# A change to a kernel

A Trainium2 kernel in raw Bass. Each change is traced through the code before it is run; then its result is given, and at the end why.

## The inputs

From the reference program:

~~~python
D_MODEL = 1024
BATCH = 1
SEQ = 256
DEPTH = 2
DEC_BATCH = 8
DEC_SEQ = 4
PAST_LEN = 1024
PAGE_SIZE = 128
N_MIXERS = 2
N_CHUNK_LAYERS = (DEPTH + 1) // 2
N_ATTN_LAYERS = DEPTH // 2
CHUNK = 128
CHUNK_WIDTH = D_MODEL
CHUNK_GROUPS = 4
CHUNK_GROUP_DIM = CHUNK_WIDTH // CHUNK_GROUPS
HEAD_DIM = 128
N_HEADS = D_MODEL // HEAD_DIM
N_KV_HEADS = N_HEADS // 2
KV_GROUP = N_HEADS // N_KV_HEADS
ROT_DIM = HEAD_DIM // 4
ROPE_THETA = 500000.0
MOBA_BLOCK = 256
MOBA_TOP_K = 3
Q_BLOCK = 8
N_EXPERT_GROUPS = 4
EXPERTS_PER_GROUP = 4
N_EXPERTS = N_EXPERT_GROUPS * EXPERTS_PER_GROUP
TOP_K_IN_GROUP = 2
D_EXPERT = D_MODEL // 4
NORM_EPS = 1e-6
NEG_INF = -1e30
kernel_name = 'hybrid_chunkmlp_moba_hmoe_step'
~~~

The reference program's inputs, by name, type and shape:

~~~text
x_prompt: float32 [1, 256, 1024]
x_sample: float32 [8, 4, 1024]
cache_k: float32 [1, 80, 128, 4, 128]
cache_v: float32 [1, 80, 128, 4, 128]
page_table: int32 [8, 8]
norm1: float32 [2, 1024]
norm2: float32 [2, 1024]
a_w_in: float32 [1, 1024, 2048]
a_g_v: float32 [1, 1024]
a_w_s: float32 [1, 4, 128, 128]
a_b_s: float32 [1, 4, 128]
a_w_out: float32 [1, 1024, 1024]
b_w_qkv: float32 [1, 1024, 2048]
b_q_norm: float32 [1, 128]
b_k_norm: float32 [1, 128]
b_w_o: float32 [1, 1024, 1024]
moe_w_group: float32 [2, 1024, 4]
moe_b_group: float32 [2, 4]
moe_w_router: float32 [2, 1024, 16]
moe_b_router: float32 [2, 16]
moe_w_gate: float32 [2, 16, 1024, 256]
moe_w_up: float32 [2, 16, 1024, 256]
moe_w_down: float32 [2, 16, 256, 1024]
~~~

## The kernel

This version passes the check below. Parts that the changes do not touch are left out, as marked.

~~~python
from contextlib import ExitStack
import concourse.bass as bass
# ... lines 3 to 8 stand in the diff
P = 128
EPS = 1e-6
NEG = -1e30
KV = 4
G = 2
NH = KV * G
ROT = 32
THETA = 500000.0
# ... lines 17 to 27 stand in the diff
class Chain:
    def __init__(self, eng, sem, base=0):
        self.eng, self.sem, self.base, self.n = eng, sem, base, 0
    def link(self, ins):
        self.n += 1
        ins.then_inc(self.sem, 1)
        self.eng.wait_ge(self.sem, self.base + self.n)
def hybrid_step(nc, t, o):
    D = t["x_prompt"].shape[2]
    TP = t["x_prompt"].shape[1]
    NB, TS = t["x_sample"].shape[0:2]
    TSA = NB * TS
    T = TP + TSA
    DEPTH = t["norm1"].shape[0]
    KT = D // P
    CH = TP // P
    NT = CH + 1
    NPAGE = t["page_table"].shape[1]
    NPOOL = t["cache_k"].shape[1]
    ROWK = KV * P
    NE = t["moe_w_gate"].shape[1]
    EF = t["moe_w_gate"].shape[3]
    FB = EF // P
    SCALE = float(P) ** -0.5
    NG = NB // GRP
    QC = NH * TS
    BLK = NPAGE * P // MOBA_BLOCK
    EP = 4
    R5 = EP + NE
    NR = NT * R5 // EP
# ... lines 58 to 60 left out
    tok = [(c * P, P) for c in range(CH)] + [(TP, TSA)]
    cols, NCONST = const_columns(T, TSA, TS)
    with ExitStack() as ctx:
        def sb(name, shape, dt=F32):
            return ctx.enter_context(nc.sbuf_tensor(name, shape, dt))
        def sem(name):
            return ctx.enter_context(nc.semaphore(name))
        PS = ctx.enter_context(nc.psum_tensor("PS", [P, 8, 512], F32))
        half_a = sb("half_a", [P, KT * D])
        half_b = sb("half_b", [P, KT * D])
        w_a = half_a[:, :].rearrange("p (k n) -> p k n", k=KT)
# ... lines 72 to 79 stand in the diff
        zT = sb("zT", [P, 2 * KT, T])
        tokbuf = sb("tokbuf", [P, NT, D])
        sq = sb("sq", [P, KT, T])
        cst = sb("cst", [P, NCONST])
        ones = sb("ones", [P, P])
# ... lines 85 to 98 left out
        lg = sb("lg", [P, NR, EP])
# ... lines 100 to 103 left out
        ex = sb("ex", [P, NR, EP])
        wsel = sb("wsel", [P, NR, EP])
        s_all = sb("s_all", [P, NR])
# ... lines 107 to 114 stand in the diff
        SnT = sb("SnT", [TSA, P])
        PnT = sb("PnT", [TSA, P])
        Sn = sb("Sn", [P, TSA])
        Pn = sb("Pn", [P, TSA])
# ... lines 119 to 124 left out
        cprod = shared[0:ROT, 0:2 * T].rearrange("p (s n) -> p s n", s=2)
        sprod = shared[0:ROT, 2 * T:4 * T].rearrange("p (s n) -> p s n", s=2)
# ... lines 127 to 134 stand in the diff
        ident = cst[:, cols["ident"]]
        keep_upper = cst[:, cols["keep_upper"]]
        causal_neg = cst[:, cols["causal_neg"]]
        cosT = cst[0:ROT, cols["cos"]]
        sinT = cst[0:ROT, cols["sin"]]
        rotate = cst[0:ROT, cols["rotate"]]
        own_causal = cst[0:TSA, cols["own_causal"]]
        own_neg = cst[:, cols["own_neg"]]
# ... lines 143 to 165 stand in the diff
                eng.wait_ge(S["xt_sb"], k + 1)
            elif n == 1:
                eng.wait_ge(S["z_sb"], k + 1)
# ... lines 169 to 175 stand in the diff
        NU = len(units)
        block = ctx.enter_context(nc.Block())
        @block.sync
        def _(sp):
            def load(dst, src, s):
                sp.dma_start(dst, src).then_inc(s, 16)
            def hold(s, value):
                sp.wait_ge(s, value)
                sp.sem_inc(S["held"], 1)
# ... lines 185 to 200 left out
            for l in range(DEPTH):
                load(w_route[:, l, :, 0:EP], t["moe_w_group"][l].rearrange("(k p) n -> p k n", p=P), S["small_in"])
                load(w_route[:, l, :, EP:R5], t["moe_w_router"][l].rearrange("(k p) n -> p k n", p=P), S["small_in"])
                load(b_route[:, l, 0:EP], t["moe_b_group"][l:l + 1, :], S["small_in"])
# ... lines 205 to 219 stand in the diff
            load(w_a, t["a_w_out"][0].rearrange("(k p) n -> p k n", p=P), S["w_out_in"])
            w_qkv = t["b_w_qkv"][0].rearrange("(k p) n -> p k n", p=P)
            sp.wait_ge(S["z"], 2 * KT)
            load(w_b, w_qkv[:, :, 0:D], S["w_q_in"])
            sp.wait_ge(S["vtok_sb"], 2 * NT)
            sp.dma_start(o["chunk"].rearrange("l b t d -> (l b t) d"), tokbuf[0:TSA, CH, :]).then_inc(S["chunk_out"], 16)
            sp.wait_ge(S["proj"], KT)
# ... lines 227 to 234 stand in the diff
                sp.dma_start(o[rows].rearrange("l a (c p) h d -> p (l a c) (h d)", p=P), src[:, 0:CH, :]).then_inc(S["rows_out"], 16)
            for rows, src in (("ks", ktok), ("vs", vrow)):
                sp.dma_start(o[rows].rearrange("l b t h d -> (l b t) (h d)"), src[0:TSA, CH, :]).then_inc(S["rows_out"], 16)
            sp.wait_ge(S["pages_in"], 16)
            sp.wait_ge(S["qkv"], 2 * KT)
# ... lines 240 to 245 left out
            with sp.Fori(0, NG) as g:
# ... lines 247 to 249 left out
                for bb in range(GRP):
                    hold(S["pv"], 1 + g * GRP + (bb - 1 if bb >= 2 else 0))
                    sequence(g * GRP + bb, v_pages[:, bb % 2], cv, s_v[bb % 2])
# ... lines 253 to 260 stand in the diff
            sp.wait_ge(S["chunk_out"], 16)
        @block.gpsimd
# ... lines 263 to 272 stand in the diff
                    pool.wait_ge(S["roped"], h - 1)
                pool.tensor_tensor(cprod[:, h % 2, :], zT[0:ROT, h, :], cosT, ALU.mult).then_inc(S["rcos"], 1)
# ... lines 275 to 280 stand in the diff
                for k in range(KT):
                    source_ready(act, n, k)
                    act.activation(sq[:, k, :], NORMS[n][0][:, k, :], ACT.Square).then_inc(S["squared"], 1)
            def root(n):
                act.wait_ge(S["meansq"], n + 1)
                act.activation(std[:, 0, :], PS[:, 7, 0:T], ACT.Sqrt, bias=eps[:, :]).then_inc(S["rooted"], 1)
# ... lines 287 to 299 stand in the diff
            for j in range(2 * KT):
                act.wait_ge(S["z"], j + 1)
                act.activation(zT[:, (j + KT) % (2 * KT), :], PS[:, j % 4, 0:T], ACT.Gelu_apprx_tanh).then_inc(S["z_sb"], 1)
                if j == KT - 1:
                    squares(1)
                if j == KT + 1:
# ... lines 306 to 311 stand in the diff
            root(3)
            for i in range(LH + 1):
                if i < LH:
# ... lines 315 to 317 left out
                    act.activation(sq[:, i % KT, :], zT[:, i, :], ACT.Square).then_inc(S["hsq"], 1)
# ... lines 319 to 325 left out
            for i in range(2 * NT):
                _, n = tok[i % NT]
# ... lines 328 to 344 left out
            with act.Fori(0, NG) as g:
# ... lines 346 to 350 left out
                for k in range(BLK):
                    w = slice(k * MOBA_BLOCK, (k + 1) * MOBA_BLOCK)
                    scores = PS[:, 6:8, :].rearrange("p a n -> p (a n)")
                    act.activation(Pd[:, w], scores[:, w], ACT.Exp, bias=dst[:, 16 + k:17 + k], scale=SCALE,
                                   accum_out=dst[:, 24 + k:25 + k]).then_inc(S["dexp"], 1)
                act.activation(Pn[:, :], Sn[:, :], ACT.Exp, bias=dst[:, 15:16], scale=SCALE,
                               accum_out=dst[:, 28:29]).then_inc(S["dexp"], 1)
                act.wait_ge(S["dpt"], g + 1)
# ... lines 359 to 371 stand in the diff
            def norm(n):
                src, col, dest = NORMS[n]
# ... lines 374 to 395 left out
            def route(l):
                link = chain.link
# ... lines 398 to 414 left out
                all5 = s_all[:, :].rearrange("p (c r) -> p c r", c=NT)
                rank5 = rank[:, :, :].rearrange("p (c r) n -> p c r n", c=NT)
                wsel5 = wsel[:, :, :].rearrange("p (c r) n -> p c r n", c=NT)
# ... lines 418 to 445 stand in the diff
                                PS[:, 2 + bb % 2, 0:NPAGE * QC].rearrange("p (j c) -> p j c", j=NPAGE)).then_inc(S["st_sb"], 1)
            dve.wait_ge(S["prep"], 1)
            dve.tensor_copy(gains[:, :], PS[:, 6, 0:5 * KT + 2]).then_inc(S["prep_sb"], 1)
            for k in range(KT):
                dve.wait_ge(S["xt"], k + 1)
                dve.tensor_copy(xT[:, k, :], PS[:, k % 4, 0:T]).then_inc(S["xt_sb"], 1)
# ... lines 452 to 462 left out
            for i in range(2 * NT):
                _, n = tok[i // 2]
# ... lines 465 to 467 left out
            for j in range(KT):
                dve.wait_ge(S["mixed"], j + 1)
                dve.tensor_tensor(uT[:, j, :], PS[:, j % 4, 0:T], uT[:, j, :], ALU.mult).then_inc(S["gated"], 1)
            project(0)
            dve.wait_ge(S["res"], KT)
# ... lines 473 to 479 stand in the diff
                    dve.wait_ge(S["qkv"], i + 1)
                    dve.tensor_copy(zT[:, i, :], PS[:, i % 4, 0:T]).then_inc(S["qkv_sb"], 1)
                h = i - 2
                if 0 <= h < LH:
                    col = 5 * KT + h // NH
# ... lines 485 to 515 left out
            with dve.Fori(0, NG) as g:
# ... lines 517 to 520 left out
                    dve.tensor_copy(kts[:, 0, :], PS[:, 0, :]).then_inc(S["kt_dve"], 1)
# ... lines 522 to 550 left out
                dve.tensor_copy(PnT[:, :], PS[0:TSA, 4, 0:P]).then_inc(S["dpt_dve"], 1)
                dve.wait_ge(S["pv"], 1 + (g + 1) * GRP)
                dve.tensor_copy(hT[:, :, bass.ds(TP + g * TG, TG)].rearrange("p h (b t) -> p h b t", b=GRP),
                                PS[:, 5, 0:P].rearrange("p (b h t) -> p h b t", b=GRP, h=NH)).then_inc(S["pv_sb"], 1)
            project(KT)
            dve.wait_ge(S["res"], 2 * KT)
# ... lines 557 to 562 stand in the diff
                for k in range(KT):
                    pe.wait_ge(S["squared"], n * KT + k + 1)
                    mm = pe.matmul(PS[:, 7, 0:T], mean_d[:, :], sq[:, k, :], start=(k == 0), stop=(k == KT - 1))
                mm.then_inc(S["meansq"], 1)
            def tiles(bank, w, col, src, s, ready=None):
                for k in range(KT):
                    if ready is not None:
                        pe.wait_ge(*ready(k))
                    mm = pe.matmul(PS[:, bank, 0:T], w[:, k, col:col + P], src[:, k, :], start=(k == 0), stop=(k == KT - 1))
# ... lines 572 to 577 left out
            def route(l):
                pe.wait_ge(S["normed"], ((2, 4)[l] + 1) * KT)
                for c, (at, n) in enumerate(tok):
                    out = PS[0:n, 6, c * R5:(c + 1) * R5]
                    pe.matmul(out, ones[0:1, 0:n], b_route[:, l, :], start=True, stop=False)
# ... lines 583 to 617 stand in the diff
                if k >= 4:
                    pe.wait_ge(S["xt_sb"], k - 3)
                for c, (at, n) in enumerate(tok):
                    mm = pe.transpose(PS[:, k % 4, at:at + n], tokbuf[0:n, c, k * P:(k + 1) * P], ident[0:n, 0:n])
                mm.then_inc(S["xt"], 1)
# ... lines 623 to 625 left out
            for j in range(4):
                mm = pe.transpose(PS[:, 5, j * P:(j + 1) * P], ws_in[:, j, :], ident)
# ... lines 628 to 643 left out
            for i in range(2 * NT):
                at, n = tok[i // 2]
                if i >= 2:
                    pe.wait_ge(S["vtok_sb"], i - 1)
                for j in range(4):
                    mm = pe.transpose(PS[0:n, 4 + i % 2, j * P:(j + 1) * P], vT[:, (i % 2) * 4 + j, at:at + n], ident)
# ... lines 650 to 652 left out
            for j in range(KT):
# ... lines 654 to 657 left out
                for c, (at, n) in enumerate(tok):
                    w = wsT[:, q, :] if c < CH else wsS[:, q, :]
                    mm = pe.matmul(PS[:, j % 4, at:at + n], tokbuf[0:n, c, j * P:(j + 1) * P], w,
                                   start=False, stop=True, skip_group_check=True)
                mm.then_inc(S["mixed"], 1)
            pe.wait_ge(S["w_out_in"], 16)
# ... lines 664 to 671 stand in the diff
                if i == KT:
                    pe.wait_ge(S["w_kv_in"], 16)
# ... lines 674 to 691 left out
            for i in range(2 * NT):
                at, n = tok[i % NT]
# ... lines 694 to 728 left out
            with pe.Fori(0, NG) as g:
# ... lines 730 to 760 left out
                for j in range(NPAGE):
                    mm = pe.transpose(PS[:, 6 + j // 4, (j % 4) * P:(j % 4 + 1) * P], ST[:, j, :], ident)
# ... lines 763 to 770 left out
                for bb in range(GRP):
                    pe.wait_ge(s_v[bb % 2], 16 * NPAGE * (2 * g + bb // 2 + 1))
                    for a in range(KV):
                        at = bb * QC + a * G * TS
# ... lines 775 to 778 left out
                        mm = pe.matmul(out, vrow[0:TSA, CH, a * P:(a + 1) * P], PnT[:, at:at + G * TS], start=False, stop=True)
                    mm.then_inc(S["pv"], 1)
            pe.wait_ge(S["pv_sb"], 1 + NG)
            pe.wait_ge(S["w_o_in"], 16)
# ... lines 783 to 798 stand in the diff
def constants(TP, NB, TS, past):
    import numpy as np
    TSA = NB * TS
    T = TP + TSA
    cols, n = const_columns(T, TSA, TS)
    c = np.zeros((P, n), np.float32)
    row, col = np.arange(P)[:, None], np.arange(P)[None, :]
# ... lines 806 to 808 left out
    half = ROT // 2
# ... lines 810 to 812 left out
    c[0:ROT, cols["cos"]] = np.tile(np.cos(ang), (2, 1))
    c[0:ROT, cols["sin"]] = np.tile(np.sin(ang), (2, 1))
# ... lines 815 to 822 left out
    for g in range(NB // GRP):
        b, s = GRP * g + row // (NH * TS), row % TS
        masks.append(np.where((q // TS == b) & (q % TS <= s), 0.0, NEG))
    c[:, cols["own_neg"]] = np.concatenate(masks, 1)
    j, i = np.arange(16) // 4, np.arange(16) % 4
# ... lines 828 to 833 stand in the diff
    import concourse.bacc as bacc
# ... lines 835 to 839 left out
    _, TP, D = inputs["x_prompt"].shape
    NB, TS, _ = inputs["x_sample"].shape
# ... lines 842 to 852 left out
~~~

## The check

Each version is built for the chip and then run in the instruction-level simulator with its race detector on. The run must end, and the outputs must be finite and agree with the reference within bounds. A version can fail by a data race, a semaphore race, a deadlock, NaN or inf, wrong values, a read of memory that it has not written, or a refusal by the build. The simulator fills memory that was never written with NaN and refuses most reads of bytes that still belong to an earlier tile.

## Change 1, to the kernel above

~~~diff
--- before.py
+++ after.py
@@ -3,6 +3,7 @@
 from concourse import mybir
 F32 = mybir.dt.float32
 I32 = mybir.dt.int32
+BF16 = mybir.dt.bfloat16
 ALU = mybir.AluOpType
 ACT = mybir.ActivationFunctionType
 AX = mybir.AxisListType
@@ -17,11 +18,15 @@
 TOP_BLOCKS = 3
 MOBA_BLOCK = 256
 GRP = 4
+SLOT = 64
+HALF = 512
 def const_columns(T, TSA, TS):
     at, out = 0, {}
     for name, n in (("ident", P), ("keep_upper", P), ("causal_neg", P), ("cos", T), ("sin", T),
                     ("rotate", ROT), ("own_causal", TSA), ("own_neg", TSA * TSA // (GRP * TS)),
-                    ("earlier", 16), ("later", 16), ("spread", TSA)):
+                    ("earlier", 16), ("later", 16), ("spread", TSA), ("before", P), ("limits", 4),
+                    ("expert_tri", 256), ("expert_slot", 16), ("extra_slot", 16), ("extra_items", 10),
+                    ("evens", 5), ("first_items", 16), ("lanes", 2 * P), ("halves", 2), ("marks", 18)):
         out[name] = slice(at, at + n)
         at += n
     return out, at
@@ -72,8 +77,7 @@
         w_b = half_b[:, :].rearrange("p (k n) -> p k n", k=KT)
         k_pages = half_a[:, :].rearrange("p (s j n) -> p s j n", s=2, j=NPAGE)
         v_pages = half_b[:, :].rearrange("p (s j n) -> p s j n", s=2, j=NPAGE)
-        ew_gate = [sb(f"ew_gate{u}", [P, KT, EF]) for u in range(2)]
-        ew_up = [sb(f"ew_up{u}", [P, KT, EF]) for u in range(2)]
+        ew_in = [sb(f"ew_in{u}", [P, KT, 2, EF]) for u in range(2)]
         ew_down = [sb(f"ew_down{u}", [P, FB, D]) for u in range(2)]
         xT = sb("xT", [P, KT, T])
         hT = sb("hT", [P, KT, T])
@@ -107,8 +111,35 @@
         s_two = sb("s_two", [P, NR])
         fac = sb("fac", [P, NT, EP])
         gates = sb("gates", [P, NT, NE])
-        gatesT = sb("gatesT", [NE, T])
-        gsel = sb("gsel", [NE, 2, T])
+        group_on = sb("group_on", [P, NT, EP])
+        chosen = sb("chosen", [P, NT, 2, NE])
+        chosen_any = sb("chosen_any", [P, NT, NE])
+        pick = sb("pick", [P, NT, 2, NE])
+        place = sb("place", [P, NT, NE])
+        past_slot = sb("past_slot", [P, NT, NE])
+        over = sb("over", [P, NE, 4])
+        extra = sb("extra", [P, NE])
+        tri = sb("tri", [P, NE * NE])
+        extra_at = sb("extra_at", [P, NE])
+        extra_off = sb("extra_off", [P, NE])
+        slots = sb("slots", [P, NT, 2])
+        gate2 = sb("gate2", [P, NT, 2])
+        gate_rest = sb("gate_rest", [P, NT, 2])
+        marks = sb("marks", [P, NT, 2, 6], BF16)
+        lanes = sb("lanes", [P, 2 * P], BF16)
+        late = tri[0:1, 0:10 * NE].rearrange("p (i e) -> p i e", i=10)
+        late_n = sb("late_n", [1, 10])
+        pairs_f = sb("pairs_f", [1, 8])
+        items = sb("items", [1, NE + 10], I32)
+        pairs = sb("pairs", [1, 1], I32)
+        table = sb("table", [P, 2, 6])
+        tok_off = sb("tok_off", [P, 4])
+        row_idx = sb("row_idx", [P, 2], I32)
+        next_out = sb("next_out", [P, 2], I32)
+        next_gate = sb("next_gate", [P, 2])
+        out_idx = [sb(f"out_idx{u}", [P, 1], I32) for u in range(2)]
+        in_idx = [sb(f"in_idx{u}", [P, 1], I32) for u in range(2)]
+        slot_gate = sb("slot_gate", [P, 2])
         qs = sb("qs", [P, NB * QC])
         stat = sb("stat", [P, 4, 2 * NH])
         dst = sb("dst", [P, 64])
@@ -127,8 +158,18 @@
         sq_flat = sq[:, :, :].rearrange("p k n -> p (k n)")
         ST = sq_flat[:, 0:NPAGE * P].rearrange("p (j c) -> p j c", j=NPAGE)
         Pd = sq_flat[:, NPAGE * P:2 * NPAGE * P]
-        silu = zT[:, 0:FB, :]
-        hid = zT[:, FB:2 * FB, :]
+        z_flat = zT[:, :, :].rearrange("p k n -> p (k n)")
+        x_slots = z_flat[:, 0:1024].rearrange("p (u n) -> p u n", u=2)
+        x_slotsT = z_flat[:, 1024:2048].rearrange("p (u j h n) -> p u j h n", u=2, j=4, h=2)
+        y_slots = z_flat[:, 2048:3072].rearrange("p (u n) -> p u n", u=2)
+        silu = z_flat[0:SLOT, 3072:3072 + EF]
+        hid = z_flat[0:SLOT, 3328:3328 + EF]
+        hidT = z_flat[:, 3584:3584 + FB * SLOT].rearrange("p (f n) -> p f n", f=FB)
+        hot = z_flat[:, 3712:3712 + 6 * P].bitcast(BF16).rearrange("p (c k n) -> p c k n", c=NT, k=2)
+        y_second = z_flat[:, 0:NT * D].rearrange("p (c n) -> p c n", c=NT)
+        x_rows = half_b[:, 0:NT * D].rearrange("p (c n) -> p c n", c=NT)
+        h_dram = nc.dram_tensor("h_rows", [T, D], F32, kind="Internal").ap()
+        y_dram = [nc.dram_tensor(f"y_rows{l}", [T, 2, D], F32, kind="Internal").ap() for l in range(DEPTH)]
         ktok = tokbuf[:, :, 0:ROWK]
         vrow = tokbuf[:, :, ROWK:2 * ROWK]
         uT, vT = zT[:, 0:KT, :], zT[:, KT:2 * KT, :]
@@ -143,23 +184,30 @@
         earlier = cst[:, cols["earlier"]]
         later = cst[:, cols["later"]]
         spread = cst[0:TS, cols["spread"]]
+        before = cst[:, cols["before"]]
+        limits = cst[:, cols["limits"]]
+        expert_tri = cst[:, cols["expert_tri"]]
+        expert_slot = cst[:, cols["expert_slot"]]
+        extra_slot = cst[:, cols["extra_slot"]]
+        halves = cst[:, cols["halves"]]
         names = """x_in const_in small_in pages_in w_v_in w_u_in w_out_in w_q_in w_kv_in w_o_in
             fill prep prep_sb xt xt_sb squared meansq rooted recip normed
             z z_sb vtok vtok_sb mixed gated proj res chunk_out
-            logits shifted exped routed gT gT_sb gsel_sb gb gu silued upped hid_sb down added dve_step
+            logits shifted exped picked counted sent hrows hrows_sb h_out yback_in ysum yt added dve_step
+            xrows xrows_sb hrows_t
             qkv qkv_sb hsq hms hroot hrec hnormed rot rcos rsin roped kvt kvt_sb rows_out gathered
             ps pneg pexp pnorm pt pt_sb po po_sb
             kt kt_dve kt_act sc st_sb sn sn_sb snr S_up dstep dbias dexp dnorm dpt dpt_act dpt_dve pv pv_sb
-            y y_sb y_out held""".split()
+            y_sum y_out held pe_held pool_held""".split()
         S = {n: sem("s_" + n) for n in names}
-        FROM_ONE = "upped hid_sb added kt sc kt_dve kt_act st_sb pv pv_sb".split()
-        s_eg = [sem(f"s_eg{u}") for u in range(2)]
-        s_eu = [sem(f"s_eu{u}") for u in range(2)]
-        s_ed = [sem(f"s_ed{u}") for u in range(2)]
+        FROM_ONE = "kt sc kt_dve kt_act st_sb pv pv_sb".split()
+        E = [{n: sem(f"e{l}_{n}") for n in """step slid planned xt xt_sb gu silued hid ht ht_sb dn y_sb hot tab idx out
+              in0 in1 w0 w1 wd0 wd1 sc0 sc1""".split()} for l in range(DEPTH)]
+        AHEAD = {"xt_sb": 2, "hid": 2, "ht_sb": 2, "y_sb": 2}
         s_k = [sem(f"s_k{u}") for u in range(2)]
         s_v = [sem(f"s_v{u}") for u in range(2)]
         NORMS = [(xT, 0, hT), (vT, 4 * KT, vT), (xT, 2 * KT, hT), (xT, KT, hT), (xT, 3 * KT, hT)]
-        ADDS = KT * NE
+        ISTEPS = 4
         DSTEPS = 12
         def source_ready(eng, n, k):
             if n == 0:
@@ -169,7 +217,7 @@
             elif n == 2:
                 eng.wait_ge(S["res"], k + 1)
             elif n == 3:
-                eng.wait_ge(S["added"], 1 + ADDS - KT + k + 1)
+                eng.wait_ge(S["added"], k + 1)
             else:
                 eng.wait_ge(S["res"], KT + k + 1)
         units = [(h, c) for h in range(NH) for c in range(CH)]
@@ -205,15 +253,27 @@
                 load(b_route[:, l, EP:R5], t["moe_b_router"][l:l + 1, :], S["small_in"])
             load(pages[:, :], t["page_table"].rearrange("b (a n) -> a (b n)", a=1), S["pages_in"])
             def expert(l, e, u):
-                for dst, name, s in ((ew_gate, "moe_w_gate", s_eg), (ew_up, "moe_w_up", s_eu), (ew_down, "moe_w_down", s_ed)):
-                    load(dst[u][:, :, :], t[name][l, bass.ds(e, 1)].rearrange("a (k p) n -> p (a k) n", p=P), s[u])
+                for f, name in enumerate(("moe_w_gate", "moe_w_up")):
+                    load(ew_in[u][:, :, f, :], t[name][l, bass.ds(e, 1)].rearrange("a (k p) n -> p (a k) n", p=P), E[l][f"w{u}"])
+                load(ew_down[u][:, :, :], t["moe_w_down"][l, bass.ds(e, 1)].rearrange("a (k p) n -> p (a k) n", p=P), E[l][f"wd{u}"])
             def experts(l):
-                with sp.Fori(0, NE // 2 - 1) as i:
+                sp.wait_ge(S["hrows_sb"], 2 * NT * (l + 1))
+                sp.dma_start(h_dram[0:TP, :].rearrange("(c p) d -> p c d", p=P), tokbuf[:, 0:CH, :]).then_inc(S["h_out"], 16)
+                sp.dma_start(h_dram[TP:T, :], tokbuf[0:TSA, CH, :]).then_inc(S["h_out"], 16)
+                sp.wait_ge(E[l]["planned"], 1)
+                n = sp.value_load(pairs[0:1, 0:1], min_val=NE // 2, max_val=NE // 2 + 5)
+                with sp.Fori(0, n - 1) as i:
                     for u in range(2):
-                        done = l * NE + 2 * i + u + 1
-                        hold(S["gu"], FB * done)
-                        hold(S["down"], KT * done)
-                        expert(l, 2 * i + 2 + u, u)
+                        e = sp.value_load(items[0:1, bass.ds(2 * i + 2 + u, 1)], min_val=0, max_val=NE - 1)
+                        hold(E[l]["dn"], 2 * i + u + 1)
+                        expert(l, e, u)
+                for u in range(2):
+                    hold(E[l][f"sc{u}"], 16 * n)
+                    hold(E[l][f"in{u}"], 16 * n + 16)
+                hold(E[l]["xt_sb"], AHEAD["xt_sb"] + 2 * n + 1)
+                for k, dst in enumerate((tokbuf, y_second)):
+                    load(dst[:, 0:CH, :], y_dram[l][0:TP, k, :].rearrange("(c p) d -> p c d", p=P), S["yback_in"])
+                    load(dst[0:TSA, CH, :], y_dram[l][TP:T, k, :], S["yback_in"])
             for u in range(2):
                 expert(0, u, u)
             sp.wait_ge(S["z"], KT)
@@ -227,8 +287,6 @@
             load(w_a, w_qkv[:, :, D:2 * D], S["w_kv_in"])
             experts(0)
             for u in range(2):
-                sp.wait_ge(S["gu"], FB * (NE - 1 + u))
-                sp.wait_ge(S["down"], KT * (NE - 1 + u))
                 expert(1, u, u)
             sp.wait_ge(S["kvt_sb"], 2 * NT)
             for rows, src in (("kp", ktok), ("vp", vrow)):
@@ -253,8 +311,9 @@
             sp.wait_ge(S["kt"], 1 + NB * NPAGE)
             load(w_a, t["b_w_o"][0].rearrange("(k p) n -> p k n", p=P), S["w_o_in"])
             experts(1)
-            sp.wait_ge(S["y_sb"], 2 * NT)
+            sp.wait_ge(S["y_sum"], 2)
             sp.dma_start(o["yp"].rearrange("a (c p) d -> p (a c) d", p=P), tokbuf[:, 0:CH, :]).then_inc(S["y_out"], 16)
+            sp.wait_ge(S["y_sum"], 3)
             sp.dma_start(o["ys"].rearrange("b t d -> (b t) d"), tokbuf[0:TSA, CH, :]).then_inc(S["y_out"], 16)
             sp.wait_ge(S["y_out"], 32)
             sp.wait_ge(S["rows_out"], 64)
@@ -263,10 +322,47 @@
         def _(pool):
             for n in FROM_ONE:
                 pool.sem_inc(S[n], 1)
+            for l in range(DEPTH):
+                for n, ahead in AHEAD.items():
+                    pool.sem_inc(E[l][n], ahead)
             for tile, value in ((ones, 1.0), (mean_d, 1.0 / D), (mean_h, 1.0 / P), (eps, EPS)):
                 pool.memset(tile[:, :], value).then_inc(S["fill"], 1)
-            pool.memset(lg[:, :, :], 0.0).then_inc(S["fill"], 1)
+            for tile in (lg, place, past_slot):
+                pool.memset(tile[:, :, :], 0.0).then_inc(S["fill"], 1)
             pool.wait_ge(S["const_in"], 16)
+            pool.tensor_copy(lanes[:, :], cst[:, cols["lanes"]]).then_inc(S["fill"], 1)
+            pool.tensor_copy(marks[:, :, :, 0:3], cst[:, cols["marks"]].rearrange("p (c k n) -> p c k n", c=NT, k=2)).then_inc(S["fill"], 1)
+            pool.tensor_copy(items[:, 0:NE], cst[0:1, cols["first_items"]]).then_inc(S["fill"], 1)
+            def experts(l):
+                def hold(s, value):
+                    pool.wait_ge(s, value)
+                    pool.sem_inc(S["pool_held"], 1)
+                def gather(u):
+                    pool.indirect_dma_start(out=x_slots[:, u, :], out_offset=None, in_=h_dram.rearrange("t (h n) -> (t h) n", h=2),
+                                            in_offset=bass.IndirectOffsetOnAxis(ap=in_idx[u][:, 0:1], axis=0),
+                                            bounds_check=2 * T - 1, oob_is_err=False).then_inc(E[l][f"in{u}"], 16)
+                pool.wait_ge(S["h_out"], 32 * (l + 1))
+                pool.wait_ge(E[l]["planned"], 1)
+                n = pool.value_load(pairs[0:1, 0:1], min_val=NE // 2, max_val=NE // 2 + 5)
+                pool.wait_ge(E[l]["idx"], 1)
+                for u in range(2):
+                    gather(u)
+                with pool.Fori(0, n) as i:
+                    hold(E[l]["idx"], i + 2)
+                    for u in range(2):
+                        hold(E[l]["xt"], 2 * i + u + 1)
+                        gather(u)
+                    for u in range(2):
+                        hold(E[l]["y_sb"], AHEAD["y_sb"] + 2 * i + u + 1)
+                        pool.indirect_dma_start(out=y_dram[l].rearrange("t k (h n) -> (t k h) n", h=2),
+                                                out_offset=bass.IndirectOffsetOnAxis(ap=out_idx[u][:, 0:1], axis=0),
+                                                in_=y_slots[:, u, :], in_offset=None,
+                                                bounds_check=4 * T - 1, oob_is_err=False).then_inc(E[l][f"sc{u}"], 16)
+                for u in range(2):
+                    pool.wait_ge(E[l][f"in{u}"], 16 * n + 16)
+                    pool.wait_ge(E[l][f"sc{u}"], 16 * n)
+                pool.sem_inc(S["pool_held"], 1)
+            experts(0)
             for h in range(LH):
                 pool.wait_ge(S["hnormed"], h + 1)
                 if h >= 2:
@@ -275,6 +371,12 @@
             pool.wait_ge(S["roped"], NH)
             pool.tensor_copy(qs[:, :].rearrange("p (b h t) -> p b h t", b=NB, h=NH),
                              zT[:, 0:NH, TP:T].rearrange("p h (b t) -> p b h t", b=NB)).then_inc(S["gathered"], 1)
+            experts(1)
+            pool.wait_ge(S["yback_in"], 2 * 4 * 16)
+            pool.wait_ge(S["xrows_sb"], 2 * NT)
+            pool.tensor_tensor(tokbuf[:, 1, :], tokbuf[:, 1, :], y_second[:, 1, :], ALU.add).then_inc(S["ysum"], 1)
+            pool.wait_ge(S["ysum"], 1)
+            pool.tensor_tensor(tokbuf[:, 1, :], tokbuf[:, 1, :], x_rows[:, 1, :], ALU.add).then_inc(S["y_sum"], 1)
         @block.scalar
         def _(act):
             def squares(n):
@@ -287,13 +389,21 @@
             def route(l):
                 act.wait_ge(S["shifted"], l + 1)
                 act.activation(ex[:, :, :], ex[:, :, :], ACT.Exp).then_inc(S["exped"], 1)
+            def rows(src_sem, base, dst, done):
+                for i in range(2 * NT):
+                    _, n = tok[i // 2]
+                    act.wait_ge(S[src_sem], base + i + 1)
+                    act.copy(dst[0:n, i // 2, (i % 2) * HALF:(i % 2 + 1) * HALF], PS[0:n, i % 4, :]).then_inc(S[done], 1)
             def experts(l):
-                with act.Fori(0, NE // 2) as i:
+                act.wait_ge(E[l]["planned"], 1)
+                n = act.value_load(pairs[0:1, 0:1], min_val=NE // 2, max_val=NE // 2 + 5)
+                with act.Fori(0, n) as i:
                     for u in range(2):
-                        e = l * NE + 2 * i + u
-                        for f in range(FB):
-                            act.wait_ge(S["gu"], e * FB + f + 1)
-                            act.activation(silu[:, f, :], PS[:, 2 * f, 0:T], ACT.Silu).then_inc(S["silued"], 1)
+                        act.wait_ge(E[l]["gu"], 2 * i + u + 1)
+                        act.activation(silu, PS[0:SLOT, 2 + u, 0:EF], ACT.Silu).then_inc(E[l]["silued"], 1)
+                        act.wait_ge(E[l]["dn"], 2 * i + u + 1)
+                        act.wait_ge(E[l][f"sc{u}"], 16 * i)
+                        act.copy(y_slots[:, u, :], PS[:, 5 + u, :]).then_inc(E[l]["y_sb"], 1)
             act.wait_ge(S["fill"], 5)
             squares(0)
             root(0)
@@ -306,6 +416,8 @@
                     root(1)
             squares(2)
             root(2)
+            act.wait_ge(S["chunk_out"], 16)
+            rows("hrows", 0, tokbuf, "hrows_sb")
             route(0)
             experts(0)
             squares(3)
@@ -359,13 +471,11 @@
                 act.copy(PdT[:, 0:4, :].rearrange("p j c -> p (j c)"), PS[:, 0, :]).then_inc(S["dpt_act"], 1)
             squares(4)
             root(4)
+            act.wait_ge(S["rows_out"], 64)
+            rows("hrows", 2 * NT, tokbuf, "hrows_sb")
             route(1)
+            rows("xrows", 0, x_rows, "xrows_sb")
             experts(1)
-            act.wait_ge(S["rows_out"], 64)
-            for i in range(2 * NT):
-                _, n = tok[i // 2]
-                act.wait_ge(S["y"], i + 1)
-                act.copy(tokbuf[0:n, i // 2, (i % 2) * 512:(i % 2 + 1) * 512], PS[0:n, i % 4, :]).then_inc(S["y_sb"], 1)
         @block.vector
         def _(dve):
             chain = Chain(dve, S["dve_step"])
@@ -418,28 +528,108 @@
                 link(dve.scalar_tensor_tensor(out=fac[:, :, :], in0=rank5[:, :, 0, :], scalar=1.0, in1=two5[:, :, 1:5],
                                               op0=ALU.is_lt, op1=ALU.mult))
                 link(dve.tensor_tensor(fac[:, :, :], fac[:, :, :], all5[:, :, 0:1].to_broadcast([P, NT, EP]), ALU.mult))
-                dve.tensor_tensor(gates[:, :, :].rearrange("p c (r n) -> p c r n", n=EP), wsel5[:, :, 1:5, :],
-                                  fac[:, :, :].unsqueeze(3).to_broadcast([P, NT, EP, EP]), ALU.mult).then_inc(S["routed"], 1)
-                dve.wait_ge(S["gT"], l + 1)
-                dve.tensor_copy(gatesT[:, :], PS[0:NE, 7, 0:T]).then_inc(S["gT_sb"], 1)
-                dve.wait_ge(S["gT_sb"], l + 1)
+                four = [P, NT, EP, EP]
+                link(dve.tensor_tensor(gates[:, :, :].rearrange("p c (r n) -> p c r n", n=EP), wsel5[:, :, 1:5, :],
+                                       fac[:, :, :].unsqueeze(3).to_broadcast(four), ALU.mult))
+                link(dve.tensor_scalar(group_on[:, :, :], rank5[:, :, 0, :], 1.0, None, ALU.is_lt))
+                for k in range(2):
+                    last = dve.scalar_tensor_tensor(out=chosen[:, :, k, :].rearrange("p c (r n) -> p c r n", n=EP),
+                                                    in0=rank5[:, :, 1:5, :], scalar=float(k),
+                                                    in1=group_on[:, :, :].unsqueeze(3).to_broadcast(four),
+                                                    op0=ALU.is_equal, op1=ALU.mult)
+                link(last)
+                dve.tensor_tensor(chosen_any[:, :, :], chosen[:, :, 0, :], chosen[:, :, 1, :], ALU.add).then_inc(S["picked"], 1)
+                dve.wait_ge(S["fill"], 10)
+                two = [P, NT, 2, NE]
+                link(dve.tensor_tensor(pick[:, :, :, :], chosen[:, :, :, :], gates[:, :, :].unsqueeze(2).to_broadcast(two), ALU.mult))
+                link(dve.tensor_reduce(gate2[:, :, :], pick[:, :, :, :], AX.X, ALU.add))
+                link(dve.tensor_copy(marks[:, :, :, 3], gate2[:, :, :]))
+                link(dve.tensor_tensor(gate_rest[:, :, :], gate2[:, :, :], marks[:, :, :, 3], ALU.subtract))
+                link(dve.tensor_copy(marks[:, :, :, 4], gate_rest[:, :, :]))
+                link(dve.tensor_tensor(marks[:, :, :, 5], gate_rest[:, :, :], marks[:, :, :, 4], ALU.subtract))
+                dve.wait_ge(S["counted"], l + 1)
+                before_me = PS[:, 7, 0:NT * NE].rearrange("p (c n) -> p c n", c=NT)
+                per_expert = PS[:, 7, NT * NE:(NT + 1) * NE]
+                link(dve.tensor_tensor(over[:, :, :], per_expert.unsqueeze(2).to_broadcast([P, NE, 4]),
+                                       limits.unsqueeze(1).to_broadcast([P, NE, 4]), ALU.is_gt))
+                link(dve.tensor_reduce(extra[:, :], over[:, :, :], AX.X, ALU.add))
+                link(dve.tensor_tensor(tri[:, :].rearrange("p (a b) -> p a b", a=NE), extra[:, :].unsqueeze(1).to_broadcast([P, NE, NE]),
+                                       expert_tri.rearrange("p (a b) -> p a b", a=NE), ALU.mult))
+                link(dve.tensor_reduce(extra_at[:, :], tri[:, :].rearrange("p (a b) -> p a b", a=NE), AX.X, ALU.add))
+                link(dve.scalar_tensor_tensor(out=extra_off[:, :], in0=extra_at[:, :], scalar=float(SLOT), in1=extra_slot,
+                                              op0=ALU.mult, op1=ALU.add))
+                three = [P, NT, NE]
+                for c, (_, m) in enumerate(tok):
+                    dve.tensor_scalar(past_slot[0:m, c, :], before_me[0:m, c, :], SLOT - 0.5, None, ALU.is_gt)
+                    last = dve.tensor_tensor(place[0:m, c, :], before_me[0:m, c, :], expert_slot[0:m, :], ALU.add)
+                link(last)
+                link(dve.tensor_tensor(past_slot[:, :, :], past_slot[:, :, :], extra_off[:, :].unsqueeze(1).to_broadcast(three), ALU.mult))
+                link(dve.tensor_tensor(place[:, :, :], place[:, :, :], past_slot[:, :, :], ALU.add))
+                link(dve.tensor_tensor(pick[:, :, :, :], chosen[:, :, :, :], place[:, :, :].unsqueeze(2).to_broadcast(two), ALU.mult))
+                dve.tensor_reduce(slots[:, :, :], pick[:, :, :, :], AX.X, ALU.add)
+                link(dve.tensor_tensor(extra_at[:, :], extra_at[:, :], extra[:, :], ALU.add))
+                link(dve.tensor_tensor(late[:, :, :], extra_at[0:1, :].unsqueeze(1).to_broadcast([1, 10, NE]),
+                                       cst[0:1, cols["extra_items"]].unsqueeze(2).to_broadcast([1, 10, NE]), ALU.is_le))
+                dve.tensor_reduce(late_n[:, :], late[:, :, :], AX.X, ALU.add)
+                link(dve.tensor_scalar(pairs_f[:, 0:5], cst[0:1, cols["evens"]], extra_at[0:1, NE - 1:NE], None, ALU.is_lt))
+                link(dve.tensor_reduce(pairs_f[:, 5:6], pairs_f[:, 0:5], AX.X, ALU.add))
+                dve.tensor_scalar(items[:, NE:NE + 10], late_n[:, :], float(NE - 1), None, ALU.min)
+                dve.tensor_scalar(pairs[:, :], pairs_f[:, 5:6], float(NE // 2), None, ALU.add).then_inc(E[l]["planned"], 1)
+                dve.wait_ge(E[l]["planned"], 1)
+            def one_hot(l, done):
+                for c, (_, m) in enumerate(tok):
+                    for k in range(2):
+                        last = dve.tensor_scalar(hot[0:m, c, k, :], lanes[0:m, :], slots[0:m, c, k:k + 1], None, ALU.is_equal)
+                last.then_inc(E[l]["hot"], 1)
+                dve.wait_ge(E[l]["hot"], done)
+                dve.tensor_scalar(slots[:, :, :], slots[:, :, :], -2.0 * SLOT, None, ALU.add).then_inc(E[l]["slid"], 1)
+            def indices(l, at):
+                tab = PS[:, 7, 0:16].rearrange("p (u n) -> p u n", u=2)
+                step = Chain(dve, E[l]["step"], at)
+                link = step.link
+                link(dve.tensor_copy(table[:, :, :], tab[:, :, 0:6]))
+                link(dve.scalar_tensor_tensor(out=tok_off[:, 0:2], in0=table[:, :, 0], scalar=-float(P), in1=table[:, :, 1],
+                                              op0=ALU.mult, op1=ALU.add))
+                for u in range(2):
+                    last = dve.tensor_scalar(in_idx[u][:, :], tok_off[:, u:u + 1], 2.0, halves[:, 0:1], ALU.mult, ALU.add)
+                last.then_inc(E[l]["idx"], 1)
+                link(dve.scalar_tensor_tensor(out=tok_off[:, 2:4], in0=tok_off[:, 0:2], scalar=2.0, in1=table[:, :, 2],
+                                              op0=ALU.mult, op1=ALU.add))
+                dve.tensor_scalar(next_out[:, :], tok_off[:, 2:4], 2.0, halves[:, 1:2], ALU.mult, ALU.add)
+                link(dve.tensor_reduce(next_gate[:, :], table[:, :, 3:6], AX.X, ALU.add))
+                assert step.n == ISTEPS
             def experts(l):
-                with dve.Fori(0, NE // 2) as i:
+                el = E[l]
+                n = dve.value_load(pairs[0:1, 0:1], min_val=NE // 2, max_val=NE // 2 + 5)
+                def x_tile(u, done):
+                    dve.wait_ge(el["xt"], done)
+                    dve.tensor_copy(x_slotsT[:, u], PS[:, u, :].rearrange("p (j h n) -> p j h n", j=4, h=2)).then_inc(el["xt_sb"], 1)
+                one_hot(l, 1)
+                dve.wait_ge(el["tab"], 1)
+                indices(l, 0)
+                x_tile(0, 1)
+                with dve.Fori(0, n) as i:
                     for u in range(2):
-                        e = l * NE + 2 * i + u
-                        dve.tensor_scalar(gsel[:, u, :], gatesT[:, :], cst[0:NE, bass.ds(2 * i + u, 1)], None,
-                                          ALU.mult).then_inc(S["gsel_sb"], 1)
-                        for f in range(FB):
-                            dve.wait_ge(S["silued"], e * FB + f + 1)
-                            dve.tensor_tensor(silu[:, f, :], PS[:, 2 * f + 1, 0:T], silu[:, f, :], ALU.mult).then_inc(S["upped"], 1)
-                            if f == 0:
-                                dve.wait_ge(S["gb"], e + 1)
-                            dve.wait_ge(S["upped"], 1 + e * FB + f + 1)
-                            dve.tensor_tensor(hid[:, f, :], PS[:, 4, 0:T], silu[:, f, :], ALU.mult).then_inc(S["hid_sb"], 1)
-                        dve.wait_ge(S["added"], 1 + e * KT)
-                        for ob in range(KT):
-                            dve.wait_ge(S["down"], e * KT + ob + 1)
-                            dve.tensor_tensor(xT[:, ob, :], PS[:, 5 + ob % 2, 0:T], xT[:, ob, :], ALU.add).then_inc(S["added"], 1)
+                        dve.wait_ge(el[f"sc{u}"], 16 * i)
+                        dve.tensor_copy(out_idx[u][:, :], next_out[:, u:u + 1])
+                    dve.tensor_copy(slot_gate[:, :], next_gate[:, :]).then_inc(el["out"], 1)
+                    dve.wait_ge(el["out"], i + 1)
+                    dve.wait_ge(el["tab"], i + 1)
+                    dve.wait_ge(el["slid"], i + 1)
+                    one_hot(l, i + 2)
+                    for u in range(2):
+                        q = 2 * i + u
+                        dve.wait_ge(el["silued"], q + 1)
+                        dve.scalar_tensor_tensor(out=hid, in0=PS[SLOT:2 * SLOT, 2 + u, 0:EF], scalar=slot_gate[0:SLOT, u:u + 1],
+                                                 in1=silu, op0=ALU.mult, op1=ALU.mult).then_inc(el["hid"], 1)
+                        x_tile(1 - u, q + 2)
+                        dve.wait_ge(el["ht"], q + 1)
+                        dve.tensor_copy(hidT, PS[:, 4, 0:FB * SLOT].rearrange("p (f n) -> p f n", f=FB)).then_inc(el["ht_sb"], 1)
+                        if u == 0:
+                            dve.wait_ge(el["tab"], i + 2)
+                            for v in range(2):
+                                dve.wait_ge(el[f"in{v}"], 16 * i + 16)
+                            indices(l, ISTEPS * (i + 1))
             def store_scores(base, bb):
                 dve.wait_ge(S["sc"], 1 + base + (bb + 1) * NPAGE)
                 dve.tensor_copy(ST[:, :, bb * QC:(bb + 1) * QC],
@@ -473,7 +663,13 @@
             norm(2)
             route(0)
             experts(0)
-            dve.wait_ge(S["added"], 1 + ADDS)
+            dve.wait_ge(S["yback_in"], 4 * 16)
+            for c, (_, m) in enumerate(tok):
+                dve.tensor_tensor(tokbuf[0:m, c, :], tokbuf[0:m, c, :], y_second[0:m, c, :], ALU.add).then_inc(S["yt"], 1)
+            for k in range(KT):
+                dve.wait_ge(S["hrows_t"], k + 1)
+                dve.tensor_tensor(xT[:, k, :], PS[:, k % 4, 0:T], xT[:, k, :], ALU.add).then_inc(S["added"], 1)
+            dve.wait_ge(S["added"], KT)
             norm(3)
             for i in range(2 * KT + 1):
                 if i < 2 * KT:
@@ -557,6 +753,11 @@
             norm(4)
             route(1)
             experts(1)
+            dve.wait_ge(S["yback_in"], 2 * 4 * 16)
+            dve.wait_ge(S["xrows_sb"], 2 * NT)
+            for c, (_, m) in ((0, tok[0]), (CH, tok[CH])):
+                chain.link(dve.tensor_tensor(tokbuf[0:m, c, :], tokbuf[0:m, c, :], y_second[0:m, c, :], ALU.add))
+                dve.tensor_tensor(tokbuf[0:m, c, :], tokbuf[0:m, c, :], x_rows[0:m, c, :], ALU.add).then_inc(S["y_sum"], 1)
         @block.tensor
         def _(pe):
             def mean_squares(n):
@@ -583,35 +784,74 @@
                     for k in range(KT):
                         mm = pe.matmul(out, hT[:, k, at:at + n], w_route[:, l, k, :], start=False, stop=(k == KT - 1))
                 mm.then_inc(S["logits"], 1)
-                pe.wait_ge(S["routed"], l + 1)
+                rows(hT, "hrows", "hrows_sb", 2 * NT * l)
+                pe.wait_ge(S["picked"], l + 1)
                 for c, (at, n) in enumerate(tok):
-                    mm = pe.transpose(PS[0:NE, 7, at:at + n], gates[0:n, c, :], ident[0:n, 0:n])
-                mm.then_inc(S["gT"], 1)
+                    for b in range(c + 1):
+                        m = tok[b][1]
+                        pe.matmul(PS[0:n, 7, c * NE:(c + 1) * NE], before[0:m, 0:n] if b == c else ones[0:m, 0:n],
+                                  chosen_any[0:m, b, :], start=(b == 0), stop=(b == c))
+                for c, (at, n) in enumerate(tok):
+                    mm = pe.matmul(PS[:, 7, NT * NE:(NT + 1) * NE], ones[0:n, :], chosen_any[0:n, c, :],
+                                   start=(c == 0), stop=(c == CH))
+                mm.then_inc(S["counted"], 1)
+            def rows(src, s, taken, base):
+                for i in range(2 * NT):
+                    at, n = tok[i // 2]
+                    if i >= 4:
+                        pe.wait_ge(S[taken], base + i - 3)
+                    for j in range(4):
+                        mm = pe.transpose(PS[0:n, i % 4, j * P:(j + 1) * P], src[:, (i % 2) * 4 + j, at:at + n], ident)
+                    mm.then_inc(S[s], 1)
             def experts(l):
-                with pe.Fori(0, NE // 2) as i:
+                el = E[l]
+                pe.wait_ge(el["planned"], 1)
+                pairs_n = pe.value_load(pairs[0:1, 0:1], min_val=NE // 2, max_val=NE // 2 + 5)
+                def table_of(ready):
+                    pe.wait_ge(el["hot"], ready)
                     for u in range(2):
-                        e = l * NE + 2 * i + u
-                        arrived = 16 * (l * (NE // 2) + i + 1)
-                        pe.wait_ge(s_eg[u], arrived)
-                        pe.wait_ge(s_eu[u], arrived)
-                        pe.wait_ge(S["upped"], 1 + e * FB)
+                        for c, (_, m) in enumerate(tok):
+                            for k in range(2):
+                                mm = pe.matmul(PS[:, 7, 8 * u:8 * u + 6], hot[0:m, c, k, u * P:(u + 1) * P], marks[0:m, c, k, :],
+                                               start=(c == 0 and k == 0), stop=(c == CH and k == 1))
+                    mm.then_inc(el["tab"], 1)
+                def rows_up(u, gathered, q):
+                    pe.wait_ge(el[f"in{u}"], gathered)
+                    pe.wait_ge(el["xt_sb"], q + 1)
+                    for j in range(4):
+                        mm = pe.transpose(PS[:, u, j * P:(j + 1) * P], x_slots[:, u, j * P:(j + 1) * P], ident)
+                    mm.then_inc(el["xt"], 1)
+                table_of(1)
+                rows_up(0, 16, 0)
+                with pe.Fori(0, pairs_n) as i:
+                    for u in range(2):
+                        q = 2 * i + u
+                        pe.wait_ge(el[f"w{u}"], 32 * (i + 1))
+                        pe.wait_ge(el["xt_sb"], AHEAD["xt_sb"] + q + 1)
+                        pe.wait_ge(el["hid"], q + 1)
+                        for k in range(KT):
+                            for f in range(2):
+                                mm = pe.matmul(PS[f * SLOT:(f + 1) * SLOT, 2 + u, 0:EF], x_slotsT[:, u, k % 4, k // 4, :],
+                                               ew_in[u][:, k, f, :], start=(k == 0), stop=(k == KT - 1))
+                        mm.then_inc(el["gu"], 1)
+                        if u == 0:
+                            pe.wait_ge(el["idx"], i + 1)
+                            table_of(i + 2)
+                        rows_up(1 - u, 16 * (i + 1 + u), q + 1)
+                        pe.wait_ge(el["hid"], AHEAD["hid"] + q + 1)
+                        pe.wait_ge(el["ht_sb"], AHEAD["ht_sb"] + q)
+                        pe.sem_inc(S["pe_held"], 1)
                         for f in range(FB):
-                            for bank, w in ((2 * f, ew_gate[u]), (2 * f + 1, ew_up[u])):
-                                for k in range(KT):
-                                    mm = pe.matmul(PS[:, bank, 0:T], w[:, k, f * P:(f + 1) * P], hT[:, k, :],
-                                                   start=(k == 0), stop=(k == KT - 1))
-                            mm.then_inc(S["gu"], 1)
-                        pe.wait_ge(S["gsel_sb"], e + 1)
-                        pe.wait_ge(S["hid_sb"], 1 + e * FB)
-                        pe.matmul(PS[:, 4, 0:T], ones[0:NE, :], gsel[:, u, :], start=True, stop=True).then_inc(S["gb"], 1)
-                        pe.wait_ge(s_ed[u], arrived)
-                        pe.wait_ge(S["hid_sb"], 1 + (e + 1) * FB)
-                        for ob in range(KT):
-                            pe.wait_ge(S["added"], 1 + e * KT + (ob - 1 if ob >= 2 else 0))
-                            for f in range(FB):
-                                mm = pe.matmul(PS[:, 5 + ob % 2, 0:T], ew_down[u][:, f, ob * P:(ob + 1) * P], hid[:, f, :],
-                                               start=(f == 0), stop=(f == FB - 1))
-                            mm.then_inc(S["down"], 1)
+                            mm = pe.transpose(PS[:, 4, f * SLOT:(f + 1) * SLOT], hid[:, f * P:(f + 1) * P], ident[0:SLOT, 0:SLOT])
+                        mm.then_inc(el["ht"], 1)
+                        pe.wait_ge(el[f"wd{u}"], 16 * (i + 1))
+                        pe.wait_ge(el["ht_sb"], AHEAD["ht_sb"] + q + 1)
+                        pe.wait_ge(el["y_sb"], q + 1)
+                        for f in range(FB):
+                            for half in range(2):
+                                mm = pe.matmul(PS[half * SLOT:(half + 1) * SLOT, 5 + u, :], hidT[:, f, :],
+                                               ew_down[u][:, f, half * HALF:(half + 1) * HALF], start=(f == 0), stop=(f == FB - 1))
+                        mm.then_inc(el["dn"], 1)
             pe.wait_ge(S["const_in"], 16)
             pe.wait_ge(S["x_in"], 32)
             for k in range(KT):
@@ -664,8 +904,14 @@
             project(0, uT, lambda k: (S["gated"], k + 1))
             mean_squares(2)
             route(0)
-            pe.wait_ge(S["gT_sb"], 1)
             experts(0)
+            pe.wait_ge(S["yt"], NT)
+            for k in range(KT):
+                if k >= 4:
+                    pe.wait_ge(S["added"], k - 3)
+                for c, (at, n) in enumerate(tok):
+                    mm = pe.transpose(PS[:, k % 4, at:at + n], tokbuf[0:n, c, k * P:(k + 1) * P], ident[0:n, 0:n])
+                mm.then_inc(S["hrows_t"], 1)
             mean_squares(3)
             pe.wait_ge(S["w_q_in"], 16)
             for i in range(2 * KT):
@@ -783,16 +1029,10 @@
             project(KT, hT)
             mean_squares(4)
             route(1)
-            pe.wait_ge(S["gT_sb"], 2)
+            pe.wait_ge(S["hrows_sb"], 4 * NT)
+            rows(xT, "xrows", "xrows_sb", 0)
+            pe.wait_ge(S["xrows_sb"], 2 * NT)
             experts(1)
-            pe.wait_ge(S["added"], 1 + 2 * ADDS)
-            for i in range(2 * NT):
-                at, n = tok[i // 2]
-                if i >= 4:
-                    pe.wait_ge(S["y_sb"], i - 3)
-                for j in range(4):
-                    mm = pe.transpose(PS[0:n, i % 4, j * P:(j + 1) * P], xT[:, (i % 2) * 4 + j, at:at + n], ident)
-                mm.then_inc(S["y"], 1)
 INPUTS = ["x_prompt", "x_sample", "cache_k", "cache_v", "page_table", "norm1", "norm2", "a_w_in", "a_g_v", "a_w_s",
           "a_b_s", "a_w_out", "b_w_qkv", "b_q_norm", "b_k_norm", "b_w_o", "moe_w_group", "moe_b_group",
           "moe_w_router", "moe_b_router", "moe_w_gate", "moe_w_up", "moe_w_down"]
@@ -828,6 +1068,24 @@
     c[:, cols["earlier"]] = i < j
     c[:, cols["later"]] = i > j
     c[0:TS, cols["spread"]] = np.arange(TS)[:, None] == q % TS
+    c[:, cols["before"]] = row < col
+    c[:, cols["limits"]] = SLOT * np.arange(1, 5)
+    e = np.arange(16)
+    c[:, cols["expert_tri"]] = (e[None, :] < e[:, None]).reshape(1, -1)
+    c[:, cols["expert_slot"]] = SLOT * e
+    c[:, cols["extra_slot"]] = SLOT * (15 - e)
+    c[:, cols["extra_items"]] = np.arange(10)
+    c[:, cols["evens"]] = 2 * np.arange(5)
+    c[:, cols["first_items"]] = e
+    c[:, cols["lanes"]] = np.tile(np.arange(SLOT), 4) + SLOT * (np.arange(2 * P) // P)
+    nt = TP // P + 1
+    half = (row[:, 0] >= SLOT).astype(np.float32)
+    c[:, cols["halves"]] = np.stack([2 * P * nt + half, 4 * P * nt + half], 1)
+    marks = np.zeros((P, nt, 2, 3), np.float32)
+    marks[..., 0] = nt - np.arange(nt)[None, :, None]
+    marks[..., 1] = row[:, :, None]
+    marks[..., 2] = np.arange(2)[None, None, :]
+    c[:, cols["marks"]] = marks.reshape(P, -1)
     return c
 def kernel(**inputs):
     import numpy as np
~~~

### Trace

1. The hunks, in order.
- Constants: BF16, SLOT 64, HALF 512, and new `cst` columns.
- Buffers: `ew_in` joins gate and up. Routing tables, `items`/`pairs` and index tiles are added. `gatesT` and `gsel` go.
- Views: `z_flat` carve-up, `x_rows` in `half_b`, DRAM `h_dram`/`y_dram`.
- Semaphores: per-layer dict `E`, AHEAD of 2, new `y_sum`, `yt`, `hrows*`, `xrows*`. `added` no longer starts at one.
- SP: weight loads by `items`, h store, y read-back, output stores behind `y_sum`.
- Pool: more fills, gathers and scatters, final add of block 1.
- ACT: `rows`, silu, `y_slots`.
- DVE: slot assignment, one-hots, indices, `hid`, final adds of blocks 0 and 2.
- PE: counting, `table_of`, `rows_up`, 64-row expert matmuls, `hrows_t`, `xrows`.
- Host: values of the constants.

2. Carve-up with T=288. `zT` has 2*8*288 = 4608 words. x_slots is 0:1024, x_slotsT 1024:2048, y_slots 2048:3072, silu to 3328, hid to 3584, hidT to 3712. `hot` is 768 words, or 1536 bf16 = 3*2*256, ending at 4480. `y_second` covers 0:3072, so it overlaps the slots and must follow them; step 8 takes that up. Semaphores: 92 names, 48 in `E` and 4 page semaphores give 144, below the 256 on the core, of which some are reserved.

3. Fill. Pool raises `fill` for four constants, `lg` fifth, `place` and `past_slot` sixth and seventh, then lanes, marks and items to 10. ACT's wait for 5 still covers `eps` and `lg`. DVE touches marks, place and past_slot only after `dve.wait_ge(S["fill"], 10)`.

4. Slot arithmetic. An expert e with p earlier tokens gives 64e+p for p<64. Otherwise it gives p+64e+64*extra_at+64*(15-e) = 1024+64*extra_at+(p-64), item 16 onward. 576 assignments allow at most 8 extras (nine would need more than 576), so n is at most 8+4 = 12, inside the bound 13, and `items` has 26 entries. `late_n` counts experts whose inclusive total is at most i, which is the owner of extra item i. Correct.

5. Indices. marks hold nt-c, row, k. For a matched lane tok_off = t-384; in_idx = 2t+half, next_out = 4t+2k+half. An empty lane gives 768 or 1536 and up, beyond the bounds 575 and 1151, so it is skipped. Its x row is stale but finite, because `zT` was filled by the z drain, and its gate is 0. Lanes 0..127 and the marks are exact in bf16, and gates travel as three bf16 pieces. The four links in `indices` match ISTEPS 4.

6. Does the expert loop wait on itself? PE before the loop: table_of(1), rows_up(0,16,0). DVE: one_hot 1, indices at 0 (`idx`=1), x_tile(0,1). Trip 0: DVE one_hot gives `hot`=2. PE does gu 1, then table_of(2), which needs hot 2 and idx 1. rows_up(1,16,1) needs the initial gather. DVE waits tab 2 and in0,in1 at 16, and raises idx to 2. Pool gathers after xt 1 and xt 2, so in0=32 feeds rows_up(0,32,2). Scatters follow y_sb 3 and 4. Trip i=4: out_idx and y_slots wait sc 64, four completed scatters; in_idx waits in 80, five gathers. Last trip: tile 2n is transposed and drained, and the (n+1)th gathers are all skipped lanes. No cycle.

7. Banks and rewrites. Banks 0/1 are reused after `xt_sb` >= q+1, meaning tile q-2 is drained. Banks 2/3 wait for hid q-2, bank 4 for ht_sb 2+q, banks 5/6 for y(q-2). Bank 7 is rewritten by table_of after `idx`, hence after the table copy. The gate and up groups write partitions 0:64 and 64:128, different quadrants; the Trainium skill's PSUM page makes groups in different quadrants independent. `hid` is rewritten after ht(q-1), `hidT` after ht(q), which completes behind dn(q-1), since matmuls complete in program order by the TensorE page.

8. Is `y_second` loaded over live slots? SP holds sc 16n, in 16n+16 and xt_sb 2+2n+1 first. That covers the scatters, the unused gathers and the last transpose. sc 16n also implies dn 2n, so `expert(1,u,u)` is free to overwrite the weights. Weight counts: two loads each to w, 32(i+1), each pair issued only after its dn. yback_in is 64, then 128. These close.

9. Layer 0 return: DVE adds three blocks (`yt` 3), PE transposes into banks 0..3 with `added` k-3, and DVE adds into xT. `source_ready` uses `added` k+1. Closed. `tokbuf` is rewritten after chunk_out 16 and, in layer 1, after rows_out 64.

10. Final sum, layer 1. DVE:
`for c, (_, m) in ((0, tok[0]), (CH, tok[CH])):` ... `.then_inc(S["y_sum"], 1)`, so blocks 0 and 2 each add one. Pool: `tokbuf[:, 1, :] ... x_rows[:, 1, :], ALU.add).then_inc(S["y_sum"], 1)`, so block 1 adds one. SP: `sp.wait_ge(S["y_sum"], 2)`, then the `yp` store reads `tokbuf[:, 0:CH, :]`, blocks 0 and 1.

11. Can 2 mean something other than blocks 0 and 1? The increments are DVE(0), DVE(2), Pool(1). Between DVE(2) and Pool(1) there is no wait: both engines start from yback_in 128 and xrows_sb 6. DVE(0)+DVE(2) makes 2 while Pool may still be adding block 1. DVE(0)+Pool(1) makes 2 as well. So different increments can satisfy the one wait. By speed, DVE runs four 1024-wide fp32 adds and Pool two at about twice the time each (GPSIMD page), so the finishes are close. Whatever the timing, no line orders the third increment against the wait. The later `wait_ge(S["y_sum"], 3)` comes after the `yp` store is issued and so cannot repair it.

12. Is the same shape present elsewhere? AHEAD increments come from Pool before `fill`, and consumers' own increments follow `fill`, so those are ordered. `ysum` is Pool only, `yt` DVE only. The other two-source counts found are closed.

13. Weighing. Routing, loop counts and buffer reuse hold. The fault is at the end: one semaphore fed by two unordered engines with an intermediate wait at 2. Its consequence may be a data race on tokbuf block 1, and the ambiguity of the wait exists on every schedule. The forecast is a semaphore race on `y_sum`, with the data race second.

Verdict before the run: it fails with a semaphore race (chance of passing: 9 in 100).

### Result

The version failed with a semaphore race.

~~~text
SemaphoreRace: SP (I-637) waits for semaphore $187 s_y_sum >= 2, which can be met by DVE (I-2418) (incremented it to 1), Pool (I-847) (incremented it to 2) and also by DVE (I-2418) (incremented it to 1), DVE (I-2421) (incremented it to 3): on hardware the wait may pass after either.
~~~

## Trying a fix

Step 11 found this fault: SP's wait for s_y_sum >= 2 is met by DVE I-2418 with Pool I-847, or by I-2418 with I-2421. A repair can count block 1 apart; Pool's own `ysum` can do it and keeps the `yp` store independent of block 2.

~~~diff
--- before.py
+++ after.py
@@ -312,7 +312,8 @@
             load(w_a, t["b_w_o"][0].rearrange("(k p) n -> p k n", p=P), S["w_o_in"])
             experts(1)
+            sp.wait_ge(S["y_sum"], 1)
+            sp.wait_ge(S["ysum"], 2)
+            sp.dma_start(o["yp"].rearrange("a (c p) d -> p (a c) d", p=P), tokbuf[:, 0:CH, :]).then_inc(S["y_out"], 16)
             sp.wait_ge(S["y_sum"], 2)
-            sp.dma_start(o["yp"].rearrange("a (c p) d -> p (a c) d", p=P), tokbuf[:, 0:CH, :]).then_inc(S["y_out"], 16)
-            sp.wait_ge(S["y_sum"], 3)
             sp.dma_start(o["ys"].rearrange("b t d -> (b t) d"), tokbuf[0:TSA, CH, :]).then_inc(S["y_out"], 16)
             sp.wait_ge(S["y_out"], 32)
@@ -377,5 +378,5 @@
             pool.tensor_tensor(tokbuf[:, 1, :], tokbuf[:, 1, :], y_second[:, 1, :], ALU.add).then_inc(S["ysum"], 1)
             pool.wait_ge(S["ysum"], 1)
-            pool.tensor_tensor(tokbuf[:, 1, :], tokbuf[:, 1, :], x_rows[:, 1, :], ALU.add).then_inc(S["y_sum"], 1)
+            pool.tensor_tensor(tokbuf[:, 1, :], tokbuf[:, 1, :], x_rows[:, 1, :], ALU.add).then_inc(S["ysum"], 1)
         @block.scalar
         def _(act):
~~~

`y_sum` now counts only DVE, block 0 and then block 2, and `ysum` only Pool's two adds. Pool's own wait for `ysum` 1 precedes its second increment. SP needs 1 and 2 before `yp`, then `y_sum` 2 before `ys`, so every count is reached and has one meaning. No space or semaphore is added. The remaining risk is a numerical or ordering fault that the first message hid; the trace's closed counts make that the smaller chance. Chance of passing: 86 in 100.

The patched version passed the check.

The run confirms that the ambiguous count is gone and that no other fault shows in the check; the patched version was not run on a chip. The patch cures the fault and takes nothing of the change away: `yp` now waits for blocks 0 and 1, as the count of 2 was meant to do, and not for block 2; `ys` then waits for block 2. Pool's reused `ysum` holds both of its adds in order, 1 then 2. The printed lines show no other place to mend.

## Why change 1 failed

With increments of 1 from two engines, as here, an intermediate wait is sound only if an increment it did not count is ordered after the wait, or after the increments it did count. DVE's second increment and Pool's had neither order. Before the change ACT alone counted the output tiles, and SP waited for their full total.

The output could also be wrong on hardware: the `yp` store could read block 1 while Pool still writes it. The Trainium skill's architecture page ("The Big Picture") says engines are independent and unsynchronised access to shared memory is a real hazard. The wrong output itself is not run.

The trace in hindsight. The forecast was right. Steps 10 and 11 decided it: they named the three increments, the wait at 2 and both ways to reach it.

Recounted numbers hold: 92 names plus 48 plus 4 make 144; n is at most 12; `hot` ends at 4480; the trip i=4 thresholds are 64 and 80.

Step 11's remark that the finishes are close is an estimate and was not needed. The patched version leaves the expert-loop waits of steps 6 to 8 unchanged, so the check found no fault there; that settles nothing about a chip. Step 13's possible data race on block 1 is the same fault's consequence, and SP's wait for `ysum` 2 closes it.

To carry over. When a change splits one result between two engines that increment a shared semaphore, list every set of increments that reaches each intermediate threshold. If a consumer needs particular parts before the full total, either order the increments that it does not count after the wait or after the ones it counts, or count the unordered producers on separate semaphores; one that a producer already has may serve.
